# A change to a kernel

A Trainium2 kernel in raw Bass. Each change is traced through the code before it is run; then its result is given, and at the end why.

## The inputs

From the reference program:

~~~python
D_MODEL = 2048
BATCH = 1
SEQ = 256
DEPTH = 1
RMS_EPS = 1e-6
ROPE_THETA = 10000.0
MIX_WIDTH = D_MODEL
HG_WIDTH = MIX_WIDTH // 2
HG_DK = 128
HG_DV = 128
HG_HEADS = HG_WIDTH // HG_DV
HG_CHUNK = 64
NSA_WIDTH = MIX_WIDTH - HG_WIDTH
NSA_DH = 64
NSA_HEADS = NSA_WIDTH // NSA_DH
NSA_KV = 2
NSA_REP = NSA_HEADS // NSA_KV
CMP_LEN = 32
CMP_STRIDE = 16
CMP_HIDDEN = 256
SEL_LEN = 64
SEL_TOP = 16
WINDOW = 512
Q_BLOCK = 128
MEM_LEN = 256
X_HEADS = 4
X_DH = 128
D_FF = ((8 * D_MODEL // 3) + 255) // 256 * 256
IN_SIZES = (HG_HEADS * HG_DK, HG_HEADS * HG_DK, HG_WIDTH, HG_WIDTH,
            NSA_WIDTH,
            NSA_KV * NSA_DH, NSA_KV * NSA_DH,
            NSA_KV * NSA_DH, NSA_KV * NSA_DH,
            NSA_KV * NSA_DH, NSA_KV * NSA_DH,
            NSA_HEADS * 3)
D_IN = sum(IN_SIZES)
kernel_name = "hybrid_hgrn2_nsa_macaron_layer"
~~~

The reference program's inputs, by name, type and shape:

~~~text
x: float32 [1, 256, 2048]
mem: float32 [1, 256, 2048]
positions: int32 [1, 256]
ffn1_norm: float32 [1, 2048]
ffn1_w_gate: float32 [1, 2048, 5632]
ffn1_w_up: float32 [1, 2048, 5632]
ffn1_w_down: float32 [1, 5632, 2048]
mix_norm: float32 [1, 2048]
w_in: float32 [1, 2048, 5936]
hgrn_lb_logits: float32 [2, 1024]
hgrn_out_norm: float32 [1, 1024]
nsa_cmp_pe: float32 [1, 32, 64]
nsa_cmp_k_w1: float32 [1, 2048, 256]
nsa_cmp_k_w2: float32 [1, 256, 64]
nsa_cmp_v_w1: float32 [1, 2048, 256]
nsa_cmp_v_w2: float32 [1, 256, 64]
w_out: float32 [1, 2048, 2048]
xattn_norm: float32 [1, 2048]
mem_norm: float32 [1, 2048]
xattn_wq: float32 [1, 2048, 512]
xattn_wk: float32 [1, 2048, 512]
xattn_wv: float32 [1, 2048, 512]
xattn_wo: float32 [1, 512, 2048]
ffn2_norm: float32 [1, 2048]
ffn2_w_gate: float32 [1, 2048, 5632]
ffn2_w_up: float32 [1, 2048, 5632]
ffn2_w_down: float32 [1, 5632, 2048]
final_norm: float32 [2048]
~~~

## The kernel

This version passes the check below. Parts that the changes do not touch are left out, as marked.

~~~python
from contextlib import ExitStack
import concourse.bass as bass
from concourse import mybir
P = 128
F32 = mybir.dt.float32
F32R = mybir.dt.float32r
I32 = mybir.dt.int32
U8 = mybir.dt.uint8
ALU = mybir.AluOpType
ACT = mybir.ActivationFunctionType
AX_X = mybir.AxisListType.X
D = 2048
SEQ = 256
NT = SEQ // P
MEM = 256
EPS = 1e-6
D_FF = 5632
HG_HEADS, HG_D = 8, 128
HG_W = HG_HEADS * HG_D
NSA_HEADS, NSA_KV, DH = 16, 2, 64
REP = NSA_HEADS // NSA_KV
CMP_LEN, CMP_STRIDE, CMP_HIDDEN = 32, 16, 256
N_CMP = (SEQ - CMP_LEN) // CMP_STRIDE + 1
CPAD = 16
X_HEADS, X_DH = 4, 128
D_IN = 4 * HG_W + NSA_HEADS * DH + 6 * NSA_KV * DH + NSA_HEADS * 3
C_NSA = 4 * HG_W
C_KV = NSA_HEADS * DH
# ... lines 29 to 39 left out
SLOTS = 4
# ... lines 41 to 46 left out
IN_GROUPS = ([(C_NSA + C_KV, NW), (C_NSA + C_KV + NW, D_IN - C_NSA - C_KV - NW),
# ... lines 48 to 86 left out
B_MIX = B_MIXN + 4
B_XAN = B_MIX + 2
B_KX = B_XAN + 4
B_F2N = B_KX + 1
B_H2 = B_F2N + 4
V_F1, V_MIX, V_XA, V_MEM, V_F2, V_LB, V_PE, V_HG = 0, 16, 32, 48, 64, 80, 96, 112
V_ROWS = 120
# ... lines 94 to 99 stand in the diff
            return ctx.enter_context(nc.semaphore(name))
        arena = ctx.enter_context(nc.sbuf_tensor("arena", [P, 206 * 1024], U8))
        base = (nc.sbuf_base - 206 * 1024 + 63) // 64 * 64
        at = [base]
        def put(name, shape, dt, size=4):
            n = size
            for s in shape[1:]:
# ... lines 107 to 128 left out
        ident = put("ident", [P, P], F32)
# ... lines 130 to 144 left out
        lb_w = put("lb_w", [P, 5, HG_HEADS], F32)
        w2 = put("w2", [P, 2, 2, DH], F32)
        at[0] = (at[0] - w_raw_at + 511) // 512 * 512 + w_raw_at
# ... lines 148 to 152 left out
        def place(name, shape, off, dt=F32):
            n = 1 if dt == U8 else 4
            for s in shape[1:]:
                n *= s
            assert ff + off + n <= ff_end, name
            return nc.alloc_sbuf_tensor_at(name, shape, dt, offset=ff + off)
        xt_raw = place("xt_raw", [P, KD, SEQ], 0)
        z_qf = place("z_qf", [P, NT, 2 * HG_W], 0)
        z_ig = place("z_ig", [P, NT, 2 * HG_W], 16384)
        z_n = place("z_n", [P, NT, W_Z], 32768)
        o1 = 32768 + 4 * NT * W_Z
        nsa_hi = nc.alloc_sbuf_tensor_at("nsa_hi", [P, KD // 2, SEQ], F32R, offset=keep)
        nsa_lo = [place(f"nsa_lo{t}", [P, 4, SEQ], 32768 + 4 * t * W_Z, F32R) for t in range(2)]
        qT = place("qT", [P, REP, SEQ], o1)
        kT = place("kT", [P, 2, NSA_KV, SEQ], o1 + 8192)
        rtmp = place("rtmp", [P, 4, NSA_HEADS * DH // 2], o1 + 12288)
        blk = place("blk", [P, KD, 66], o1 + 12288)
        blk_hi = place("blk_hi", [P, KD, 66], o1 + 16640, F32R)
        blk_lo = place("blk_lo", [P, KD, 66], o1 + 20992, F32R)
        o2 = o1 + 25344
        hid = place("hid", [P, CMP_HIDDEN], o2)
        hidT = place("hidT", [P, 2, 64], o2 + 1024)
        hid_rep = place("hid_rep", [P, 2, NSA_KV, REP * N_CMP], o2 + 1536)
        kcT = place("kcT", [P, 32], o2 + 3456)
        v_blk = place("v_blk", [P, NSA_KV, REP * DH], o2 + 3584)
        gate = place("gate", [P, NT, NSA_HEADS, 3], o2 + 7680)
        mx = place("mx", [P, NT, NSA_HEADS, 2], o2 + 8064)
        sm = place("sm", [P, NT, NSA_HEADS, 2], o2 + 8320)
        rc = place("rc", [P, NT, NSA_HEADS, 2], o2 + 8576)
        cstat = place("cstat", [P, NT, 2, NSA_HEADS], o2 + 8832)
        pc = place("pc", [P, NT, NSA_HEADS * N_CMP], o2 + 9088)
        pcT = place("pcT", [P, NT, NSA_KV, P], o2 + 11008)
        prob = [place("prob0", [P, 2, 512], o1 + 12288), place("prob1", [P, 2, 512], o1 + 16640),
                sg]
        probT = place("probT", [P, 2, 512], o1 + 20992)
# ... lines 188 to 195 left out
            return t_
        fT = place_xt("fT", [P, HG_HEADS, SEQ])
        qfT = place_xt("qfT", [P, HG_HEADS, SEQ])
        kgT = place_xt("kgT", [P, HG_HEADS, SEQ])
        tots = {1: fT}
        for m in LEVELS[1:]:
            tots[m] = place_xt(f"tot{m}", [P, HG_HEADS, SEQ // m])
# ... lines 203 to 210 stand in the diff
        mix_lo = place("mix_lo", [P, KD // 2, SEQ], 8192, F32R)
        px = place("px", [P, X_HEADS, NT, MEM], 0)
        pxT = place("pxT", [P, X_HEADS, MEM // P, SEQ], 8192)
        xst = place("xst", [P, 3, X_HEADS, NT], 45056)
        OX = 40
        MEM_T = 28
        psum = ctx.enter_context(nc.psum_tensor("psum", [P, 8, 512], F32))
# ... lines 218 to 231 left out
        mask_loaded = sem("mask_loaded")
# ... lines 233 to 291 left out
        hq_turned = sem("hq_turned")
        hq_taken = sem("hq_taken")
        kf_ready = sem("kf_ready")
        dg_done = sem("dg_done")
        dg_taken = sem("dg_taken")
        qk_ready = sem("qk_ready")
        lv_done = sem("lv_done")
# ... lines 299 to 304 stand in the diff
        ho_sq = sem("ho_sq")
        ho_gated = sem("ho_gated")
        ho_var = sem("ho_var")
        ho_std = sem("ho_std")
        g_silu = sem("g_silu")
        mix_ready = sem("mix_ready")
        qx_ready = sem("qx_ready")
# ... lines 312 to 335 left out
        def cols(w, j, c0, width):
            return w[KT_U * P * j:KT_U * P * (j + 1), c0:c0 + width].rearrange("(k p) n -> p k n", p=P)
        def dyn_cols(w, j, chunk):
            return w[KT_U * P * j:KT_U * P * (j + 1), bass.ts(chunk, NW)].rearrange("(k p) n -> p k n", p=P)
        @block.sync
        def _(sp):
# ... lines 342 to 355 left out
            def gate_up(u0, wg, wu, k0):
# ... lines 357 to 362 left out
                with sp.Fori(1, FF_CHUNKS) as ch:
                    for k, w in enumerate((wg, wu)):
# ... lines 365 to 381 left out
            for i, (g, j) in enumerate(MID):
                if i == 2 * U_G:
                    sp.wait_ge(z_ready, 1)
                    sp.dma_start(lvl_f32[:], c["lvl_mask"]).then_inc(mask_loaded, 16)
                src = cols(a["cw1"], j, 0, NW) if g == CMP else cols(a["w_in"], j, *IN_GROUPS[g])
                load(U_IN + i, (U_IN + i) % SLOTS, src)
            for i, (n, j) in enumerate(OUT_ORDER):
# ... lines 389 to 400 left out
            for i, (n, j) in enumerate(XO_GATE):
# ... lines 402 to 408 left out
            for t in range(NT):
                rows = slice(t * P, (t + 1) * P)
                sp.wait_ge(out_ready, 2 * t + 1)
                sp.dma_start(out[rows, 0:C_ACT], x[:, t, 0:C_ACT]).then_inc(stored, 16)
                sp.wait_ge(out_scaled, t + 1)
                sp.dma_start(out[rows, C_ACT:D - NW], x[:, t, C_ACT:D - NW]).then_inc(stored, 16)
                sp.wait_ge(out_ready, 2 * t + 2)
                sp.dma_start(out[rows, D - NW:], hb[:, t, :]).then_inc(stored, 16)
            sp.wait_ge(stored, 16 * 6)
        @block.scalar
        def _(act):
            chain = [0]
            def link(ins):
                chain[0] += 1
                ins.then_inc(act_step, 1)
                act.wait_ge(act_step, chain[0])
            def split(u, slot, turn_no, first=False):
# ... lines 426 to 428 left out
                nc.scalar.activation(w_hi[:, slot], w_raw[:, slot], ACT.Copy).then_inc(w_hi_ready, 1)
# ... lines 430 to 437 left out
            def take(b, pos, dst, kt, scale=None, junk=None):
                act.wait_ge(turned, b + 1)
                if scale is None:
                    nc.scalar.activation(dst[:, kt:kt + 4, :] if isinstance(kt, int) else dst[:, bass.ts(kt[0], 4), :],
                                         turn[pos], ACT.Copy).then_inc(turn_hi, 1)
# ... lines 443 to 462 left out
            def load_tables():
                act.dma_start(ident[:], c["ident"]).then_inc(ident_loaded, 16)
# ... lines 465 to 538 left out
            def ffn_down(u0, norm, b_h, b_x, s_x, xr):
                for n in range(D_CHUNKS):
# ... lines 541 to 559 left out
                    if b_x is None and n == D_CHUNKS - 1:
                        nc.scalar.activation(std[:, norm, :], rstd[:, N_F2, :], ACT.Sqrt)
                        for t in range(NT):
# ... lines 563 to 568 left out
                            nc.scalar.activation(x[:, t, C_ACT:D - NW], x[:, t, C_ACT:D - NW], ACT.Copy,
# ... lines 570 to 585 left out
            for b in range(2):
                act.wait_ge(q_turned, b + 1)
                nc.scalar.activation(qT[:, 4 * b:4 * b + 4, :], turn[b], ACT.Copy).then_inc(q_taken, 1)
            fill(FILL_Q)
            act.wait_ge(k_turned, 1)
            nc.scalar.activation(kT[:].rearrange("p b g s -> p (b g) s"), turn[0], ACT.Copy).then_inc(k_taken, 1)
            act.wait_ge(blk_ready, 1)
            nc.scalar.activation(blk_hi[:], blk[:], ACT.Copy).then_inc(blk_hi_ready, 1)
# ... lines 594 to 607 left out
            nc.scalar.activation(pcT[0:REP * N_CMP], psum[0:REP * N_CMP, 6, :].rearrange("p (t g s) -> p t g s", t=NT, g=2),
                                 ACT.Copy).then_inc(pcT_ready, 1)
            def width(i):
                return P if i < 8 else 2 * P
            def exps(i):
                t, h0 = i // 8, 2 * (i % 8)
                act.wait_ge(s_taken, i + 1)
                for hh in range(2):
                    for b in range(2):
                        w = width(i)
                        r = prob[i % 3][:, hh, b * w:(b + 1) * w]
                        last = nc.scalar.activation(r, r, ACT.Exp, scale=DH ** -0.5,
                                                    bias=mx[:, t, h0 + hh, b:b + 1],
                                                    accum_out=sm[:, t, h0 + hh, b:b + 1])
                last.then_inc(e_ready, 1)
            def takeT(m):
# ... lines 624 to 627 left out
                nc.scalar.activation(probT[:, m % 2, 0:w], psum[:, 6, 0:w], ACT.Copy).then_inc(pT_ready, 1)
            hg_at = [0]
            def recurrence_step():
                k = hg_at[0]
                hg_at[0] += 1
                if k == 0:
# ... lines 634 to 637 left out
                    for h in range(4, HG_HEADS):
                        last = nc.scalar.activation(fT[:, h, :], fT[:, h, :], ACT.Identity,
                                                    scale=lb_w[:, 1, h:h + 1], bias=lb_w[:, 0, h:h + 1])
                    last.then_inc(f_late, 1)
                elif k == 1:
                    for b in range(2):
                        act.wait_ge(hq_turned, b + 1)
                        nc.scalar.activation(qfT[:, 4 * b:4 * b + 4, :], hturn[b], ACT.Copy).then_inc(hq_taken, 1)
                elif k == 2:
                    act.wait_ge(z_ready, len(IN_GROUPS))
# ... lines 648 to 660 stand in the diff
                    step(U_OUT + out_at[0])
                    out_at[0] += 1
            def slot(q):
                if q < SLOTS_U:
                    fill(ITEM_UNITS[q])
                else:
                    out_fill(1)
            def take_o(k):
                t, g = k // 2, k % 2
                act.wait_ge(pv_done, REP * (k + 1))
                nc.scalar.activation(nsa_hi[:, 4 * g:4 * g + 4, t * P:(t + 1) * P],
                                     psum[:, 7, :].rearrange("p (j s) -> p j s", s=P), ACT.Copy).then_inc(o_hi, 1)
# ... lines 673 to 689 left out
            nc.scalar.activation(att_x[:].rearrange("p h s -> p (h s)"),
                                 psum[:, 6:8, :].rearrange("p b n -> p (b n)"), ACT.Copy).then_inc(cross_taken, 1)
# ... lines 692 to 704 left out
            for i, n in enumerate(OUT_COLS):
# ... lines 706 to 723 left out
            for j in range(U_G):
                step(U_XQ + j)
                if j == 2:
                    act.wait_ge(turned, B_KX + 1)
                    nc.scalar.activation(kxT[:, 0:2, :], turn[0][:, 0:2, :], ACT.Copy).then_inc(turn_hi, 1)
# ... lines 729 to 731 left out
            nc.scalar.activation(qxT[:], turn[0], ACT.Copy).then_inc(qx_taken, 1)
# ... lines 733 to 742 left out
            for h in range(X_HEADS):
                act.wait_ge(xp_turned, h + 1)
                nc.scalar.activation(pxT[:, h].rearrange("p k s -> p (k s)"), psum[:, 4 + h, :], ACT.Copy)\
# ... lines 746 to 749 left out
            nc.scalar.activation(vx[:, 1, :], pair[0][:, 1, :], ACT.Copy, scale=rstd[:, N_MEM, 1:2]).then_inc(vx_ready, 1)
            step(U_MEMV + 7)
            for i in range(2):
                act.wait_ge(xo_done, i + 1)
                nc.scalar.activation(ffT_hi[:, OX + 2 * i:OX + 2 * i + 2, :], turn[0][:, 2 * i:2 * i + 2, :], ACT.Copy)\
# ... lines 755 to 771 left out
        def _(dve):
            chain = [0]
            def link(ins):
                chain[0] += 1
                ins.then_inc(dve_step, 1)
                dve.wait_ge(dve_step, chain[0])
# ... lines 778 to 785 left out
            def fill(n):
                for _ in range(n):
# ... lines 788 to 791 left out
                    if g != CMP and j == U_G - 1:
                        c0, width = IN_GROUPS[g]
# ... lines 794 to 980 left out
            for g in range(NSA_KV):
                last = nc.vector.tensor_tensor(
                    v_blk[0:n_rows, g, :].rearrange("p (r d) -> p r d", d=DH),
                    psum[0:n_rows, 5, 64 + g * DH:64 + (g + 1) * DH].unsqueeze(1).broadcast_to([n_rows, REP, DH]),
                    diag_blk[0:n_rows, :].unsqueeze(2).broadcast_to([n_rows, REP, DH]), ALU.mult)
# ... lines 986 to 988 left out
            for t in range(NT):
# ... lines 990 to 993 left out
                link(nc.vector.tensor_tensor(
                    pc[:, t, :].rearrange("p (j e n) -> p e j n", e=2, n=N_CMP),
                    psum[:, 6:8, t * REP * N_CMP:(t + 1) * REP * N_CMP].rearrange("p e (j n) -> p e j n", n=N_CMP),
                    cmp_add[:, t, :].unsqueeze(1).unsqueeze(1).broadcast_to([P, 2, REP, N_CMP]), ALU.add))
                link(nc.vector.tensor_reduce(cm, p3, AX_X, ALU.max))
                nc.vector.tensor_tensor(p3, p3, cm.unsqueeze(2).broadcast_to(sh), ALU.subtract).then_inc(sc_ready, 1)
            for t in range(NT):
# ... lines 1001 to 1003 left out
                link(nc.vector.tensor_tensor(p3, p3, cmp_mul[:, t, :].unsqueeze(1).broadcast_to(sh), ALU.mult))
                link(nc.vector.tensor_reduce(cs, p3, AX_X, ALU.add))
                link(nc.vector.tensor_scalar(cs, cs, 1e-30, None, ALU.max))
                link(nc.vector.reciprocal(cs, cs))
                link(nc.vector.tensor_tensor(cs, cs, gate[:, t, :, 0], ALU.mult))
                nc.vector.tensor_tensor(p3, p3, cs.unsqueeze(2).broadcast_to(sh), ALU.mult).then_inc(pc_ready, 1)
            fill(FILL_PC)
            def maxima(i):
# ... lines 1012 to 1016 left out
                for hh in range(2):
                    for b in range(2):
                        last = nc.vector.tensor_tensor_reduce(
                            out=prob[i % 3][:, hh, b * w:(b + 1) * w], in0=psum[:, 4 + hh, b * w:(b + 1) * w],
                            in1=causal[:, SEQ - w:SEQ], scale=1.0, scalar=-3e38, op0=ALU.add, op1=ALU.max,
                            accum_out=mx[:, t, h0 + hh, b:b + 1])
                link(last)
                nc.vector.tensor_scalar(mx[:, t, h0:h0 + 2, :], mx[:, t, h0:h0 + 2, :], -DH ** -0.5, None, ALU.mult)\
                  .then_inc(s_taken, 1)
            def weigh(i):
# ... lines 1027 to 1030 left out
                link(nc.vector.tensor_scalar(r, sm[:, t, h0:h0 + 2, :], 1e-30, None, ALU.max))
                link(nc.vector.reciprocal(r, r))
                link(nc.vector.tensor_tensor(r, r, gate[:, t, h0:h0 + 2, 1:3], ALU.mult))
                for hh in range(2):
                    for b in range(2):
                        p = prob[i % 3][:, hh, b * w:(b + 1) * w]
                        last = nc.vector.tensor_scalar(p, p, rc[:, t, h0 + hh, b:b + 1], None, ALU.mult)
# ... lines 1038 to 1059 left out
            def recurrence_step():
# ... lines 1061 to 1064 left out
                if k == 1:
                    dve.wait_ge(f_sig, 1)
                    for h in range(4):
                        last = nc.vector.tensor_scalar(fT[:, h, :], fT[:, h, :], lb_w[:, 1, h:h + 1],
                                                       lb_w[:, 0, h:h + 1], ALU.mult, ALU.add)
                    link(last)
                    for half in range(2):
                        hs = slice(4 * half, 4 * half + 4)
                        if half:
                            dve.wait_ge(f_late, 1)
# ... lines 1075 to 1091 stand in the diff
                m = LEVELS[l]
                hs = slice(4 * half, 4 * half + 4)
                dve.wait_ge(qk_ready, n + 1)
                dve.wait_ge(lv_done, n + 1)
                q4 = qfT[:, hs].rearrange("p h (b x m) -> p (h b) x m", x=2, m=m)
                k4 = kgT[:, hs].rearrange("p h (b x m) -> p (h b) x m", x=2, m=m)
                t4 = tots[m][:, hs].rearrange("p h (b x) -> p (h b) x", x=2)
                nb = HG_HEADS // 2 * SEQ // (2 * m)
                if l:
                    dve.wait_ge(tot_ready, n - 1)
                nc.vector.tensor_tensor(q4[:, :, 1, :], q4[:, :, 1, :],
                                        t4[:, :, 0].unsqueeze(2).broadcast_to([P, nb, m]), ALU.mult)
# ... lines 1104 to 1121 stand in the diff
                else:
                    out_fill(1)
            for i in range(18):
                if i < 16:
                    maxima(i)
                slot(2 * i)
                if i >= 6 and i % 4 == 2 and i < 18:
# ... lines 1129 to 1139 left out
            for t in range(NT):
                dve.wait_ge(ho_sq, t + 1)
                link(nc.vector.tensor_reduce(hst[:, 0, t, :], fT[:, 4 * t:4 * t + 4, :].rearrange("p h (x d) -> p (h x) d", x=2),
# ... lines 1143 to 1147 left out
            for t in range(NT):
                dve.wait_ge(ho_std, t + 1)
                link(nc.vector.reciprocal(hst[:, 3, t], hst[:, 2, t]))
                dve.wait_ge(ho_gated, t + 1)
                o3v = z_ig[:, t, HG_W:].rearrange("p (h d) -> p h d", d=HG_D)
                last = nc.vector.tensor_tensor(o3v, o3v, hst[:, 3, t, :].unsqueeze(2).broadcast_to([P, HG_HEADS, HG_D]),
# ... lines 1154 to 1159 left out
            for i, n in enumerate(OUT_COLS):
# ... lines 1161 to 1192 left out
            for h in range(X_HEADS):
                dve.wait_ge(xs_done, h + 1)
                link(nc.vector.tensor_reduce(xst[:, 2, h, :], psum[:, 4 + h, :].rearrange("p (t s) -> p t s", t=NT),
# ... lines 1196 to 1198 left out
            for h in range(X_HEADS):
                dve.wait_ge(xe_ready, h + 1)
                link(nc.vector.reciprocal(xst[:, 2, h, :], xst[:, 1, h, :]))
# ... lines 1202 to 1238 left out
            for t in range(NT):
# ... lines 1240 to 1247 left out
                link(nc.vector.tensor_reduce(var[:, N_FIN, t:t + 1], ss[:, N_FIN, t, :], AX_X, ALU.add))
# ... lines 1249 to 1257 left out
        def _(pool):
            for n in range(2 * len(LEVELS) - 2):
                m = LEVELS[n // 2]
                hs = slice(4 * (n % 2), 4 * (n % 2) + 4)
                t4 = tots[m][:, hs].rearrange("p h (b x) -> p (h b) x", x=2)
                if n < 2:
                    pool.wait_ge(kf_ready, n + 1)
                else:
# ... lines 1266 to 1271 stand in the diff
                pe.wait_ge(w_lo_ready, u + 1)
                for kk in range(KT_U):
                    for t in range(NT):
                        ts = slice(t * P, (t + 1) * P)
                        passes = ((hi[:, khi + kk, ts], w_hi), (hi[:, khi + kk, ts], w_lo), (lo[:, klo + kk, ts], w_hi))
                        for n, (act_t, w) in enumerate(passes):
                            mm = nc.tensor.matmul(dst[:, t, 0:width], act_t, w[:, slot, kk, 0:width],
                                                  start=(first and kk == 0 and n == 0),
                                                  stop=(last and kk == KT_U - 1 and n == 2))
                mm.then_inc(unit_done, 1)
            def half_unit(u, k0, dst, t, last):
                if t == 0:
                    pe.wait_ge(w_lo_ready, u + 1)
                ts = slice(t * P, (t + 1) * P)
                for kk in range(KT_U):
                    passes = ((ffT_hi[:, k0 + kk, ts], w_hi), (ffT_hi[:, k0 + kk, ts], w_lo), (ffT_lo[:, k0 + kk, ts], w_hi))
                    for n, (act_t, w) in enumerate(passes):
                        mm = nc.tensor.matmul(dst[:, t, :], act_t, w[:, u % SLOTS, kk, :], start=False,
                                              stop=(last and kk == KT_U - 1 and n == 2))
                if last:
                    mm.then_inc(fin_done, 1)
            def batch(b, pos, src, wait_taken=True):
                if wait_taken:
                    pe.wait_ge(turn_lo, b)
                for j in range(4):
                    for t in range(NT):
                        tr = nc.tensor.transpose(turn[pos][:, j, t * P:(t + 1) * P], src(j, t), ident[:])
# ... lines 1299 to 1301 left out
            def ffn_up(u0, b_x, b_h, b_x3, free_b, base_c):
                def body(ch, first):
                    for k in range(2 if first and base_c else 0, 2 * U_G):
# ... lines 1305 to 1315 left out
                        elif b_x is not None and k == U_G:
                            pe.wait_ge(*free_b)
                        elif k == 2 * U_G - 1:
# ... lines 1319 to 1321 left out
                        if k == 3:
# ... lines 1323 to 1325 left out
                            elif b_x3 is not None:
# ... lines 1327 to 1331 left out
            def ffn_down(u0, b_h, b_x, base_c, xr):
                for n in range(D_CHUNKS):
                    for k in range(U_D):
# ... lines 1335 to 1347 left out
                        if k == 3:
# ... lines 1349 to 1351 left out
                            elif b_x is not None:
# ... lines 1353 to 1357 left out
            def fill(n):
                for _ in range(n):
# ... lines 1360 to 1362 left out
                    if g == CMP:
# ... lines 1364 to 1366 left out
                        for kk in range(KT_U):
                            for n_, (tok, w) in enumerate(((blk_hi, w_hi), (blk_hi, w_lo), (blk_lo, w_hi))):
                                mm = nc.tensor.matmul(psum[0:66, 0, :], tok[:, 2 * j + kk, :], w[:, u % SLOTS, kk, :],
                                                      start=(j == 0 and kk == 0 and n_ == 0),
                                                      stop=(j == U_G - 1 and kk == KT_U - 1 and n_ == 2))
                        mm.then_inc(unit_done, 1)
# ... lines 1373 to 1398 left out
            for b in range(2):
                for g in range(NSA_KV):
                    for t in range(NT):
                        k0 = C_KV + 256 * (b + 1) + g * DH
                        for half in range(2):
                            mm = nc.tensor.matmul(turn[0][half * DH:(half + 1) * DH, 2 * b + g, t * P:(t + 1) * P],
                                                  z_n[:, t, k0:k0 + DH], ident[:], start=True, stop=True)
            mm.then_inc(k_turned, 1)
            pe.wait_ge(q_taken, 2)
            for xk in range(2):
                for g in range(NSA_KV):
                    for t in range(NT):
                        for par in range(2):
                            c0 = (2 * xk + g) * P + t * (P // 2)
                            k0 = C_KV + xk * 128 + g * DH
                            mm = nc.tensor.matmul(psum[par * DH:(par + 1) * DH, 6, c0:c0 + P // 2],
                                                  z_n[:, t, k0:k0 + DH], ident[:, par::2], start=True, stop=True)
            mm.then_inc(tok_turned, 1)
# ... lines 1417 to 1422 left out
            for k in range(2):
                tr = nc.tensor.transpose(psum[:, 4, k * 64:(k + 1) * 64], hid[0:64, k * P:(k + 1) * P], ident[0:64, 0:64])
# ... lines 1425 to 1427 left out
            for half in range(2):
                for k in range(2):
                    nc.tensor.matmul(psum[half * DH:(half + 1) * DH, 5, 0:32], w2[:, 0, k, :], hidT[:, k, 0:32],
                                     start=(k == 0), stop=(k == 1))
            for g in range(NSA_KV):
                for k in range(2):
                    mm = nc.tensor.matmul(psum[0:REP * N_CMP, 5, 64 + g * DH:64 + (g + 1) * DH], hid_rep[:, k, g, :],
                                          w2[:, 1, k, :], start=(k == 0), stop=(k == 1))
            mm.then_inc(kvc_done, 1)
            fill(FILL_SC)
            pe.wait_ge(kvc_ready, 1)
            for t in range(NT):
                for h in range(NSA_HEADS):
                    r = slice((h % 2) * DH, (h % 2 + 1) * DH)
                    c0 = (t * REP + h // 2) * N_CMP
                    mm = nc.tensor.matmul(psum[:, 6 + h % 2, c0:c0 + N_CMP], qT[r, h // 2, t * P:(t + 1) * P],
                                          kcT[r, (h // REP) * CPAD:(h // REP) * CPAD + N_CMP], start=True, stop=True)
                mm.then_inc(sc_done, 1)
            fill(FILL_PC)
            for t in range(NT):
                pe.wait_ge(pc_ready, t + 1)
                for g in range(NSA_KV):
                    n_rows = REP * N_CMP
                    tr = nc.tensor.transpose(psum[0:n_rows, 6, (2 * t + g) * P:(2 * t + g + 1) * P],
                                             pc[:, t, g * n_rows:(g + 1) * n_rows], ident[:])
            tr.then_inc(pc_turned, 1)
            def scores(i):
# ... lines 1455 to 1458 left out
                for hh in range(2):
                    h = h0 + hh
                    r = slice((h % 2) * DH, (h % 2 + 1) * DH)
                    for b in range(2):
                        mm = nc.tensor.matmul(psum[:, 4 + hh, b * w:(b + 1) * w], qT[r, h // 2, t * P:(t + 1) * P],
                                              kT[r, b, h // REP, 0:w], start=True, stop=True)
                mm.then_inc(s_done, 1)
            def turn_p(m):
                i, hh = m // 2, m % 2
# ... lines 1468 to 1473 left out
                for k in range(2 * w // P):
                    tr = nc.tensor.transpose(psum[:, 6, k * P:(k + 1) * P], prob[i % 3][:, hh, k * P:(k + 1) * P], ident[:])
                tr.then_inc(p_turned, 1)
            def values(i):
# ... lines 1478 to 1489 left out
                for b in range(2):
                    for kk in range(nk):
                        for hh in range(2):
                            c0 = C_KV + 256 * (b + 1) + 128 + g * DH
                            mm = nc.tensor.matmul(psum[hh * DH:(hh + 1) * DH, 7, (r // 2) * P:(r // 2 + 1) * P],
                                                  z_n[:, kk, c0:c0 + DH],
                                                  probT[:, hh, (b * nk + kk) * P:(b * nk + kk + 1) * P], start=False,
                                                  stop=(b == 1 and kk == nk - 1), skip_group_check=True)
                mm.then_inc(pv_done, 2)
            hg_at = [0]
            def recurrence_step():
# ... lines 1501 to 1504 left out
                if k < 2:
                    for b in range(2):
# ... lines 1507 to 1510 left out
                        for j in range(4):
                            for t in range(NT):
                                c0 = (HG_W if k == 0 else 0) + (4 * b + j) * HG_D
                                tr = nc.tensor.transpose(hturn[b][:, j, t * P:(t + 1) * P],
                                                         z_qf[:, t, c0:c0 + HG_D], ident[:])
                        tr.then_inc(f_turned if k == 0 else hq_turned, 1)
                    return
                if k == 2:
                    pe.wait_ge(hq_taken, 2)
                    for b in range(4):
                        if b % 2 == 0:
# ... lines 1522 to 1553 stand in the diff
                for _ in range(n):
                    i = out_at[0]
                    c, j = OUT_ORDER[i]
                    u = U_OUT + i
                    out_at[0] += 1
                    if i < OUT_NSA:
                        if j % 2 == 0:
# ... lines 1561 to 1586 left out
                slot(2 * i + 1)
                if i >= 2:
                    turn_p(2 * i - 3)
            values(15)
            for k in range(HG_STEPS):
                recurrence_step()
# ... lines 1593 to 1605 stand in the diff
                for h in range(HG_HEADS):
                    dst = psum[:, 4 + 2 * t + h // 4, (h % 4) * P:(h % 4 + 1) * P]
                    vs = slice(h * HG_D, (h + 1) * HG_D)
                    mm = nc.tensor.matmul(dst, att[:, h, t, :], z_ig[:, t, vs], start=True, stop=(t == 0))
                    if t == 1:
                        mm = nc.tensor.matmul(dst, att_x[:, h, :], z_ig[:, 0, vs], start=False, stop=True)
                mm.then_inc(ho_done, 1)
# ... lines 1613 to 1649 left out
            for h in range(X_HEADS):
                for t in range(NT):
                    tr = nc.tensor.transpose(turn[0][:, h, t * P:(t + 1) * P], qx[:, t, h * X_DH:(h + 1) * X_DH], ident[:])
# ... lines 1653 to 1655 left out
            for h in range(X_HEADS):
                for t in range(NT):
                    mm = nc.tensor.matmul(psum[:, 4 + h, t * MEM:(t + 1) * MEM], qxT[:, h, t * P:(t + 1) * P],
                                          kxT[:, h, :], start=True, stop=True)
                mm.then_inc(xs_done, 1)
            value_unit(3)
            value_unit(4)
            for h in range(X_HEADS):
                pe.wait_ge(xp_ready, h + 1)
                for k in range(MEM // P):
                    for t in range(NT):
                        tr = nc.tensor.transpose(psum[:, 4 + h, k * SEQ + t * P:k * SEQ + (t + 1) * P],
                                                 px[:, h, t, k * P:(k + 1) * P], ident[:])
# ... lines 1669 to 1673 left out
            for h in range(X_HEADS):
                pe.wait_ge(xpT_ready, max(h + 1, 2))
                for k in range(MEM // P):
                    mm = nc.tensor.matmul(turn[0][:, h, :], vx[:, k, h * X_DH:(h + 1) * X_DH], pxT[:, h, k, :],
                                          start=(k == 0), stop=(k == 1))
                if h % 2:
                    mm.then_inc(xo_done, 1)
            for i, (n, j) in enumerate(XO_GATE):
# ... lines 1682 to 1694 left out
                elif n >= 2 and j == 0:
# ... lines 1696 to 1702 left out
            ffn_down(U_DN2, B_H2, None, FF_CHUNKS, 12)
            for k in range(U_D - SLOTS, U_D):
                half_unit(U_DN2 + U_D * (D_CHUNKS - 1) + k, 2 * k, pair[1], 1, k == U_D - 1)
def constants():
    import numpy as np
    tok = np.arange(P)
    end = np.arange(N_CMP) * CMP_STRIDE + CMP_LEN - 1
# ... lines 1710 to 1720 stand in the diff
    return {
        "ident": np.eye(P, dtype=np.float32),
        "inv_f": np.broadcast_to(inv.astype(np.float32), (P, half)).copy(),
        "causal": causal.astype(np.float32),
        "cmp_add": np.where(valid, 0.0, NEG).astype(np.float32),
        "cmp_mul": valid.astype(np.float32),
        "diag_blk": blk,
        "lvl_mask": masks,
    }
def kernel(**inputs):
    import numpy as np
# ... lines 1732 to 1734 left out
    laid = {
        "x": inputs["x"][0], "mem": inputs["mem"][0], "pos": inputs["positions"][0],
        "xt": inputs["x"][0].T, "memt": inputs["mem"][0].T,
        "vec": np.concatenate([inputs[name].reshape(-1, P) for name in (
# ... lines 1739 to 1742 left out
        "cw1": np.concatenate([inputs["nsa_cmp_k_w1"][0], inputs["nsa_cmp_v_w1"][0]], axis=1),
# ... lines 1744 to 1750 left out
    for name, value in laid.items():
        arrays["in_" + name] = np.ascontiguousarray(value)
# ... lines 1753 to 1762 left out
~~~

## The check

Each version is built for the chip and then run in the instruction-level simulator with its race detector on. The run must end, and the outputs must be finite and agree with the reference within bounds. A version can fail by a data race, a semaphore race, a deadlock, NaN or inf, wrong values, a read of memory that it has not written, or a refusal by the build. The simulator fills memory that was never written with NaN and refuses most reads of bytes that still belong to an earlier tile.

## Change 1, to the kernel above

~~~diff
--- before.py
+++ after.py
@@ -94,6 +94,8 @@
 C_ACT = 1024
 N_F1, N_MEM, N_MIX, N_XA, N_F2, N_FIN = range(6)
 LEVELS = [1, 2, 4, 8, 16, 32, 64]
+CB = 32
+N_IN = 5
 def layer_program(nc, a, c, out):
     with ExitStack() as ctx:
         def sem(name):
@@ -203,8 +205,10 @@
         hst = place("hst", [P, 4, NT, HG_HEADS], 88576)
         att = place("att", [P, HG_HEADS, NT, P], 0)
         att_x = place("att_x", [P, HG_HEADS, P], 8192)
-        lvl_f32 = place("lvl_f32", [P, len(LEVELS), P // 2], 86016)
-        lvl_mask = place("lvl_mask", [P, len(LEVELS), P // 2], 88064, U8)
+        att_c = place("att_c", [P, HG_HEADS, NT, CB], 12288)
+        lvl_f32 = place("lvl_f32", [P, N_IN * CB // 2 + CB], 86016)
+        lvl_mask = place("lvl_mask", [P, N_IN, CB // 2], 88064, U8)
+        ident_c = lvl_f32[:, N_IN * CB // 2:]
         qx = place("qx", [P, NT, X_HEADS * X_DH], 16384)
         qxT = place("qxT", [P, X_HEADS, SEQ], 20480)
         mix_hi = place("mix_hi", [P, KD // 2, SEQ], 0, F32R)
@@ -299,6 +303,8 @@
         tot_ready = sem("tot_ready")
         lv_taken = sem("lv_taken")
         lv_top = sem("lv_top")
+        att_spread = sem("att_spread")
+        att_zeroed = sem("att_zeroed")
         cross_done = sem("cross_done")
         cross_taken = sem("cross_taken")
         ho_done = sem("ho_done")
@@ -648,13 +654,24 @@
                     for t in range(NT):
                         last = nc.scalar.activation(z_ig[:, t, HG_W:], z_ig[:, t, HG_W:], ACT.Silu)
                     last.then_inc(g_silu, 1)
-                elif k >= 15:
+                elif k >= 3 + 2 * N_IN:
                     n, half = k - 3, (k - 3) % 2
-                    act.wait_ge(dg_taken, 4)
+                    hs = slice(4 * half, 4 * half + 4)
+                    m = LEVELS[n // 2]
+                    if m == CB:
+                        act.wait_ge(lv_taken, 2 * N_IN - 1 + half)
+                        for j in range(P // CB):
+                            rows = slice(CB * j, CB * j + CB)
+                            last = nc.scalar.activation(att[rows, hs, :, rows].rearrange("p h t s -> p (h t) s"),
+                                                        att_c[rows, hs].rearrange("p h t s -> p (h t) s"), ACT.Copy)
+                        last.then_inc(att_spread, 1)
                     act.wait_ge(lv_done, n + 1)
-                    nc.scalar.activation(att[0:P // 2, 4 * half:4 * half + 4, :, P // 2:P].rearrange("p h t s -> p (h t) s"),
-                                         psum[0:P // 2, 4 + n % 4, :].rearrange("p (c s) -> p c s", s=P // 2),
-                                         ACT.Copy).then_inc(lv_top, 1)
+                    for s in range(P // (2 * m)):
+                        r0 = 2 * m * s
+                        last = nc.scalar.activation(att[r0:r0 + m, hs, :, r0 + m:r0 + 2 * m].rearrange("p h t s -> p (h t) s"),
+                                                    psum[r0:r0 + m, 4 + n % 4, 0:8 * m].rearrange("p (c s) -> p c s", s=m),
+                                                    ACT.Copy)
+                    last.then_inc(lv_top, 1)
             out_at = [0]
             def out_fill(n):
                 for _ in range(n):
@@ -1075,17 +1092,16 @@
                         nc.vector.tensor_scalar(kgT[:, hs], fT[:, hs], -1.0, 1.0, ALU.mult, ALU.add).then_inc(kf_ready, 1)
                     return
                 if k == 2:
-                    for b in range(4):
-                        dve.wait_ge(dg_done, b + 1)
-                        nc.vector.tensor_tensor(att[:, 2 * b:2 * b + 2].rearrange("p h t s -> p (h t) s"),
-                                                psum[:, 4 + b, :].rearrange("p (c s) -> p c s", s=P),
-                                                ident[:].unsqueeze(1).broadcast_to([P, 4, P]), ALU.mult)\
-                          .then_inc(dg_taken, 1)
+                    dve.wait_ge(mask_loaded, 16)
                     for half in range(2):
                         hs = slice(4 * half, 4 * half + 4)
+                        dve.wait_ge(dg_done, half + 1)
+                        nc.vector.tensor_tensor(att_c[:, hs].rearrange("p h t s -> p (h t) s"),
+                                                psum[:, 4 + half, 0:8 * CB].rearrange("p (c s) -> p c s", s=CB),
+                                                ident_c.unsqueeze(1).broadcast_to([P, 8, CB]), ALU.mult)\
+                          .then_inc(dg_taken, 1)
                         nc.vector.tensor_tensor(qfT[:, hs], qfT[:, hs], fT[:, hs], ALU.mult).then_inc(qk_ready, 1)
-                    dve.wait_ge(mask_loaded, 16)
-                    link(nc.vector.tensor_copy(lvl_mask[:], lvl_f32[:]))
+                    link(nc.vector.tensor_copy(lvl_mask[:].rearrange("p l q -> p (l q)"), lvl_f32[:, 0:N_IN * CB // 2]))
                     return
                 n = k - 3
                 l, half = n // 2, n % 2
@@ -1104,18 +1120,17 @@
                 nc.vector.tensor_tensor(k4[:, :, 0, :], k4[:, :, 0, :],
                                         t4[:, :, 1].unsqueeze(2).broadcast_to([P, nb, m]),
                                         ALU.mult).then_inc(qk_ready, 1)
+                if l >= N_IN:
+                    return
                 if l:
                     dve.wait_ge(lv_taken, n - 1)
-                if m == P // 2:
-                    return
-                for s in range(2):
-                    rows, qs = slice(s * P // 2, (s + 1) * P // 2), slice(s * P // 4, (s + 1) * P // 4)
-                    a6 = att[rows, hs].rearrange("p h t (s b x m) -> p (h t) s b x m", s=2, x=2, m=m)
-                    m4 = lvl_mask[rows, l, qs].rearrange("p (b m) -> p b m", m=m).unsqueeze(1)
-                    last = nc.vector.copy_predicated(
-                        a6[:, :, s, :, 1, :], m4.broadcast_to([P // 2, 8, P // (4 * m), m]),
-                        psum[rows, 4 + n % 4, 0:2 * P].rearrange("p (c b m) -> p c b m", c=8, m=m))
-                last.then_inc(lv_taken, 1)
+                else:
+                    dve.wait_ge(dg_taken, half + 1)
+                a5 = att_c[:, hs].rearrange("p h t (b x m) -> p (h t) b x m", x=2, m=m)
+                m4 = lvl_mask[:, l, :].rearrange("p (b m) -> p b m", m=m).unsqueeze(1)
+                nc.vector.copy_predicated(
+                    a5[:, :, :, 1, :], m4.broadcast_to([P, 8, CB // (2 * m), m]),
+                    psum[:, 4 + n % 4, 0:4 * CB].rearrange("p (c b m) -> p c b m", c=8, m=m)).then_inc(lv_taken, 1)
             def slot(q):
                 if q < SLOTS_U:
                     fill(ITEM_UNITS[q])
@@ -1266,6 +1281,12 @@
                     pool.wait_ge(tot_ready, n - 1)
                 nc.gpsimd.tensor_tensor(tots[2 * m][:, hs].rearrange("p h b -> p (h b)"),
                                         t4[:, :, 0], t4[:, :, 1], ALU.mult).then_inc(tot_ready, 1)
+            pool.wait_ge(hq_turned, 2)
+            pool.wait_ge(tot_ready, 2 * len(LEVELS) - 2)
+            for i, (r0, r1, c0, c1) in enumerate(((CB, 2 * CB, 0, CB), (3 * CB, P, 2 * CB, 3 * CB), (2 * CB, P, 0, 2 * CB))):
+                if i:
+                    pool.wait_ge(att_zeroed, i)
+                nc.gpsimd.memset(att[r0:r1, :, :, c0:c1].rearrange("p h t s -> p (h t) s"), 0.0).then_inc(att_zeroed, 1)
         @block.tensor
         def _(pe):
             def unit(u, slot, hi, khi, lo, klo, dst, width, first, last):
@@ -1522,32 +1543,38 @@
                             pe.wait_ge(kf_ready, b // 2 + 1)
                         for hh in range(2):
                             for t in range(NT):
-                                h, ts = 2 * b + hh, slice(t * P, (t + 1) * P)
-                                mm = nc.tensor.matmul(psum[:, 4 + b, (2 * hh + t) * P:(2 * hh + t + 1) * P],
-                                                      kgT[:, h, ts], qfT[:, h, ts], start=True, stop=True)
-                        mm.then_inc(dg_done, 1)
+                                for j in range(P // CB):
+                                    h, r0 = 2 * b + hh, t * P + j * CB
+                                    c0 = (2 * (h % 4) + t) * CB
+                                    mm = nc.tensor.matmul(psum[j * CB:(j + 1) * CB, 4 + b // 2, c0:c0 + CB],
+                                                          kgT[:, h, r0:r0 + CB], qfT[:, h, r0:r0 + CB],
+                                                          start=True, stop=True)
+                        if b % 2:
+                            mm.then_inc(dg_done, 1)
                     return
                 n = k - 3
                 half, m = n % 2, LEVELS[n // 2]
                 pe.wait_ge(qk_ready, n + 1)
-                if n < 4:
+                if n < 2:
                     pe.wait_ge(dg_taken, n + 1)
-                else:
+                elif n >= 4:
                     pe.wait_ge(lv_taken, n - 3)
                 for hh in range(4):
                     h = 4 * half + hh
                     for t in range(NT):
-                        if m == P // 2:
-                            c0 = (2 * hh + t) * m
-                            mm = nc.tensor.matmul(psum[0:m, 4 + n % 4, c0:c0 + m], kgT[:, h, t * P:t * P + m],
-                                                  qfT[:, h, t * P + m:(t + 1) * P], start=True, stop=True)
+                        if m < CB:
+                            for j in range(P // CB):
+                                r0, c0 = t * P + j * CB, (2 * hh + t) * (CB // 2)
+                                q_late = qfT[:, h, r0:r0 + CB].rearrange("p (b x m) -> p b x m", x=2, m=m)[:, :, 1, :]
+                                mm = nc.tensor.matmul(
+                                    psum[j * CB:(j + 1) * CB, 4 + n % 4, c0:c0 + CB // 2].rearrange("p (b m) -> p b m", m=m),
+                                    kgT[:, h, r0:r0 + CB], q_late, start=True, stop=True)
                             continue
-                        for s in range(2):
-                            r0, c0 = t * P + s * P // 2, (2 * hh + t) * (P // 4)
-                            q_late = qfT[:, h, r0:r0 + P // 2].rearrange("p (b x m) -> p b x m", x=2, m=m)[:, :, 1, :]
-                            mm = nc.tensor.matmul(
-                                psum[s * P // 2:(s + 1) * P // 2, 4 + n % 4, c0:c0 + P // 4].rearrange("p (b m) -> p b m", m=m),
-                                kgT[:, h, r0:r0 + P // 2], q_late, start=True, stop=True)
+                        for s in range(P // (2 * m)):
+                            p0, c0 = 2 * m * s, (2 * hh + t) * m
+                            r0 = t * P + p0
+                            mm = nc.tensor.matmul(psum[p0:p0 + m, 4 + n % 4, c0:c0 + m], kgT[:, h, r0:r0 + m],
+                                                  qfT[:, h, r0 + m:r0 + 2 * m], start=True, stop=True)
                 mm.then_inc(lv_done, 1)
             out_at = [0]
             def out_fill(n):
@@ -1593,13 +1620,15 @@
                 if k in HG_FILL:
                     out_fill(1)
             pe.wait_ge(qk_ready, 2 * len(LEVELS) + 2)
-            pe.wait_ge(lv_taken, 2 * len(LEVELS) - 2)
+            pe.wait_ge(lv_top, 2)
             for h in range(HG_HEADS):
                 mm = nc.tensor.matmul(psum[:, 6 + h // 4, (h % 4) * P:(h % 4 + 1) * P], kgT[:, h, 0:P],
                                       qfT[:, h, P:SEQ], start=True, stop=True)
             mm.then_inc(cross_done, 1)
             out_fill(1)
-            pe.wait_ge(lv_top, 2)
+            pe.wait_ge(lv_top, 4)
+            pe.wait_ge(att_spread, 2)
+            pe.wait_ge(att_zeroed, 3)
             for t in range(NT):
                 if t:
                     pe.wait_ge(cross_taken, 1)
@@ -1710,11 +1739,13 @@
     valid = end[None, None, :] <= (tok[:, None, None] + P * np.arange(NT)[None, :, None])
     key = np.arange(SEQ)
     causal = np.where(key[None, :] <= tok[:, None] + P, 0.0, NEG)
-    masks = np.zeros((P, len(LEVELS), P // 2), np.float32)
-    for l, m in enumerate(LEVELS):
-        late = (np.arange(P // (2 * m))[:, None] * 2 * m + m + np.arange(m)[None, :]).ravel()
-        hit = (tok[:, None] // (2 * m) == late[None, :] // (2 * m)) & (tok[:, None] % (2 * m) < m)
-        masks[:, l, :] = hit
+    masks = np.zeros((P, N_IN * CB // 2 + CB), np.float32)
+    row = tok % CB
+    for l, m in enumerate(LEVELS[:N_IN]):
+        late = (np.arange(CB // (2 * m))[:, None] * 2 * m + m + np.arange(m)[None, :]).ravel()
+        hit = (row[:, None] // (2 * m) == late[None, :] // (2 * m)) & (row[:, None] % (2 * m) < m)
+        masks[:, l * CB // 2:(l + 1) * CB // 2] = hit
+    masks[:, N_IN * CB // 2:] = row[:, None] == np.arange(CB)[None, :]
     blk = (tok[:, None] // N_CMP == np.arange(REP)[None, :]).astype(np.float32)
     half = DH // 2
     inv = 10000.0 ** (-np.arange(half, dtype=np.float64) / half)
~~~

### Trace

**1. The hunks, in order.**
- Globals `CB = 32`, `N_IN = 5`.
- `att_c` at 12288. `lvl_f32` becomes [P, 112], `lvl_mask` becomes [P, 5, 16], and `ident_c` is a view of `lvl_f32`.
- Semaphores `att_spread`, `att_zeroed`.
- ACT: steps n = 10..13 copy PSUM blocks into `att`; n = 10, 11 also spread `att_c`.
- DVE step 2: diagonal product into `att_c`, from banks 4 and 5, and a flat mask copy.
- DVE levels: predicated copies only for l < 5, into `att_c`.
- Pool: three memsets of `att`.
- PE: 32-row diagonal blocks, levels up to m = 32 in 32-row blocks, new waits before the cross and output matmuls.
- `constants`: masks of shape (P, 112).

**2. Placement.** `att` is 8·2·128·4 = 8192 bytes (0..8192). `att_x` is 4096 (8192..12288). `att_c` is 8·2·32·4 = 2048 (12288..14336). All lie under `z_qf`, 2·2048·4 = 16384 bytes. `lvl_f32` ends at 86464 and `lvl_mask` at 88144, below `hst` at 88576. Who still reads `z_qf` when `att_c` is written? PE's transposes of it run in steps 0 and 1, and DVE waits on `dg_done`, which PE raises in step 2. `mix_lo` covers `att_c` later; the lines that write it are left out, but the mix needs the output matmuls, which wait for `att_spread`.

**3. Mask load.** `sp.dma_start(lvl_f32[:], c["lvl_mask"])` now moves [128, 112] and `masks` is (P, 5·16+32) = (128, 112). DVE reads `ident_c` first, and `dve.wait_ge(mask_loaded, 16)` has moved above that read. The load depends only on `z_ready` 1, so no cycle forms. The mask copy is [P, 80] to [P, 80], and `link` holds DVE until it lands, before any predicated copy.

**4. Diagonal blocks.** For b = 0, h = 0, t = 0, j = 3, PE writes `psum[96:128, 4, 0:32]`. For b = 1, h = 3, t = 1, c0 = 7·32 = 224, ending at 256 = 8·CB. b = 2, 3 use bank 5. Is partition 96 legal with M = 32? The Trainium skill's TensorE page says column tiles start at 0/32/64/96, and K = 128 uses a single row tile. Whether the builder has a narrower check of its own cannot be seen. Each matmul has `start=True, stop=True`; its bit clearing reaches one quadrant of the bank, and nothing accumulates there.

`dg_done` reaches 1 after b = 1 and 2 after b = 3, and DVE waits `half + 1`. Half 0 then overwrites `qfT` heads 0..3 while PE reads heads 4..7: disjoint. DVE's column order (h t) is 2·(h%4)+t, PE's order. All four quadrants of 0:256 are written, so `att_c` becomes fully defined, zero off the diagonal.

**5. PE levels n = 0..9.** n = 0 uses bank 4 and waits `dg_taken` 1; n = 1 uses bank 5 and waits 2. n = 2, 3 use banks 6, 7 with only `qk_ready`. Who read those banks last? The turned q, closed by `pe.wait_ge(hq_taken, 2)` at step 2, earlier on the same queue. n = 4 waits `lv_taken` 1 (bank 4, n = 0). n = 9 waits 6 (bank 5, n = 5).

For m = 1, c0 is at most 7·16 = 112 and ends at 128 = 4·CB. The output view is (b=16, m=1), as is `q_late`. For m = 16, b = 1. DVE's read `0:4*CB` with c = 8 gives b·m = 16, and mask width 16 agrees.

**6. DVE levels.** At l = 0 the predicated copy follows the diagonal product on the same bytes, a write after a write on one engine. `dve.wait_ge(dg_taken, half + 1)` supplies the wait. At n = 2, `lv_taken` ≥ 1 covers n = 0; at n = 9, ≥ 8 covers n = 7, the same half. PSUM is only the data input; mask and output are in SBUF. Masks: with `row = tok % CB`, `hit` marks keys in the early half of the query's 2m block, so a 32-block's lower triangle stays zero.

`if l >= N_IN: return` comes after `qk_ready`, so that total is still 2 + 14 = 16. `lv_taken` now ends at 10.

**7. Does any printed wait exceed the new totals?** PE at n = 10..13 waits `lv_taken` 7..10, and 10 is reached by n = 9. Banks: 10→6, 11→7, 12→4, 13→5, freed by n = 6, 7, 8, 9. The old waits for `lv_taken` 12 and `dg_taken` 4 are gone. `lv_top` now ends at 4 and PE waits 2, then 4.

**8. ACT.** k = 13 gives n = 10, m = 32, half 0: it waits `lv_taken` 9, meaning n = 8, the last half-0 copy. n = 11 waits 10, meaning n = 9. The spread writes `att[rows, hs, :, rows]` for rows 0, 32, 64, 96. Then `lv_done` 11 and, for s = 0, 1, rows 0..32 → columns 32..64 and rows 64..96 → columns 96..128, from columns 0:256 of bank 6. PE filled just those rows and columns (p0 = 0, 64; c0 ≤ 224). For m = 64 there is one block, rows 0..64, columns 64..128, 512 columns.

Could these earlier waits make a cycle with the interleaved fills? ACT at k = 13 needs PE through n = 10 and DVE through n = 8. PE and DVE need from ACT only work queued at earlier k. They do not wait on `lv_top` inside the loop. No cycle appears in the printed lines.

**9. Pool memsets.** Regions: rows 32..64 × columns 0..32; rows 96..128 × 64..96; rows 64..128 × 0..64. Does Pool overwrite `z_qf` too soon? `pool.wait_ge(hq_turned, 2)` follows PE's last transposes, and the f transposes precede them on PE, which completes matmuls in order. The `tot_ready` wait of 12 equals the loop's 12 increments. Pool touches SBUF only.

**10. Coverage of `att`.** Rows 0..31: diagonal, m = 32, m = 64. Rows 32..63: zero, diagonal, m = 64. Rows 64..95: zero 0..64, diagonal, m = 32. Rows 96..127: zero 0..64, zero 64..96, diagonal. Every byte has one writer and the regions are disjoint, so Pool and ACT need no mutual order. PE waits `att_spread` 2, `att_zeroed` 3 and `lv_top` 4 before reading.

**11. Cross and output banks.** The cross matmul writes banks 6, 7, last read by ACT for n = 10, 11; `pe.wait_ge(lv_top, 2)` closes that. Outputs at t = 0 use banks 4, 5 after `lv_top` 4, and at t = 1 banks 6, 7 after `cross_taken`. A collision would need one of these waits to be short, and none is.

**12. Weighing.** No fault appears. The riskiest new access is Pool's early memset over `z_qf`, closed by `pool.wait_ge(hq_turned, 2)`; next comes the unwritten-block risk in `att`, closed by the coverage count. What remains is an unprinted wait on an old total, or a builder check on partition 96. The forecast is that the version will pass.

Verdict before the run: it passes the check (chance of passing: 82 in 100).

### Result

The version passed the check. It also gave the right result on a Trainium2 chip.

## Why change 1 passed

A near version failed with a data race:

~~~text
RaceCondition: Serialization hazard (Pool instruction with Q7 core 2 writing SBUF partitions 32-47 then Pool instruction with Q7 core 0 writing SBUF partitions 32-47): the earlier instruction is Pool instruction #17 and engine Pool is only synchronized with Pool instructions through #15 when the current instruction issues; two Q7 cores both reading, or both writing, the same 16 SBUF partitions at the same time can corrupt data and hang the Pool engine (seen on trn2 hardware). Make the Pool engine wait for the earlier instruction's completion before it issues the current one.
Earlier instruction:
[cut]
~~~

From that version to this one:

~~~diff
--- before.py
+++ after.py
@@ -1283,5 +1283,8 @@
                                         t4[:, :, 0], t4[:, :, 1], ALU.mult).then_inc(tot_ready, 1)
             pool.wait_ge(hq_turned, 2)
-            for r0, r1, c0, c1 in ((CB, 2 * CB, 0, CB), (3 * CB, P, 2 * CB, 3 * CB), (2 * CB, P, 0, 2 * CB)):
+            pool.wait_ge(tot_ready, 2 * len(LEVELS) - 2)
+            for i, (r0, r1, c0, c1) in enumerate(((CB, 2 * CB, 0, CB), (3 * CB, P, 2 * CB, 3 * CB), (2 * CB, P, 0, 2 * CB))):
+                if i:
+                    pool.wait_ge(att_zeroed, i)
                 nc.gpsimd.memset(att[r0:r1, :, :, c0:c1].rearrange("p h t s -> p (h t) s"), 0.0).then_inc(att_zeroed, 1)
         @block.tensor
~~~

The riskiest place is Pool's own queue, where the memsets follow the recurrence products. Counted from the operand's start partition, each product starts at 0, so core 2 writes partitions 32-47. The first memset starts at `CB`, so core 0 writes 32-47. The third starts at 64, so core 2 writes 96-111, which core 0 wrote in the second. Program order does not hold one core back for another.

`pool.wait_ge(tot_ready, 2 * len(LEVELS) - 2)` waits for 12, the loop's whole count, before the first memset. `pool.wait_ge(att_zeroed, i)` puts each later memset behind the one before it.

The near version lacked both. Its message, core 2 then core 0 on 32-47, fits only a product followed by the first memset. Likely that is the last product: the loop's final wait is for `tot_ready` 10, leaving two products unawaited, which agrees with #17 against "through #15". The memset pair on 96-111 was not reported; that the second wait alone is needed is not run.

The deciding rule, that two Q7 cores may not both write the same 16 partitions unordered, comes from the message. The GPSIMD page adds that consecutive Pool instructions are no barrier between cores. The kernel before the change had only the products, all starting at 0, so each core kept its partitions.

The trace in hindsight. The forecast was right, but its ranking missed the Pool core hazard. Step 9 counted the `tot_ready` wait correctly as 12 yet asked only about `z_qf`; the `att_zeroed` waits between memsets were never examined, and step 12 put `hq_turned` first.

Step 3 is false: "The load depends only on `z_ready` 1". It also stands behind the first 2·`U_G` `load` calls of the `MID` loop, and behind whatever the sync queue issues before that loop.

The coverage of `att` in step 10 and the bank and semaphore counts in steps 5 to 8 and 11 hold on recount. The claim about q's banks in step 5, and the no-cycle claim in step 8, rested partly on left-out lines. The passes settle the doubts about partition 96 and an unprinted old total.

To carry over. When a change adds Pool instructions whose operands start at another partition than earlier ones, work out each core's 16 partitions from each start, and check that a wait on completion separates two instructions that give the same partitions to different cores.
